# A change to a kernel

A Trainium2 kernel in raw Bass. Each change is traced through the code before it is run; then its result is given, and at the end why.

## The inputs

From the reference program:

~~~python
D_MODEL = 2048
BATCH = 1
SEQ = 256
DEPTH = 2
N_MIXERS = 2
POOL_WINDOWS = (2, 4, 8, 16)
N_POOL_GROUPS = len(POOL_WINDOWS)
POOL_GROUP = D_MODEL // N_POOL_GROUPS
RET_HEADS = 8
RET_QK_DIM = D_MODEL
RET_V_DIM = 2 * D_MODEL
RET_HEAD_QK = RET_QK_DIM // RET_HEADS
RET_HEAD_V = RET_V_DIM // RET_HEADS
RET_CHUNK = 128
ROPE_BASE = 10000.0
D_FF = 4 * D_MODEL
N_POOL_LAYERS = (DEPTH + 1) // 2
N_RET_LAYERS = DEPTH // 2
EPS = 1e-6
ADA_SCALE = 0.5
kernel_name = 'hybrid_pool_retention_adaln_trunk'
_drawn_inputs = setup_inputs
def setup_inputs(seed: int = 0) -> dict:
    key = jax.random.key(seed)
    ks = jax.random.split(key, 13)
    D = D_MODEL
    nrm = jax.random.normal
    x = nrm(ks[0], (BATCH, SEQ, D), jnp.float32)
    c = nrm(ks[1], (BATCH, D), jnp.float32)
    ada_w = nrm(ks[2], (DEPTH, 2, D, 3 * D), jnp.float32) * (ADA_SCALE * D ** -0.5)
    ada_b = nrm(ks[3], (DEPTH, 2, 3 * D), jnp.float32) * 0.02
    norm_g = 1.0 + 0.05 * nrm(ks[4], (DEPTH, 2, D), jnp.float32)
    pool_w = nrm(ks[5], (N_POOL_LAYERS, N_POOL_GROUPS, POOL_GROUP, POOL_GROUP), jnp.float32) * POOL_GROUP ** -0.5
    pool_scale = 1.0 + 0.1 * nrm(ks[6], (N_POOL_LAYERS, D), jnp.float32)
    ret_w_in = nrm(ks[7], (N_RET_LAYERS, D, 2 * RET_QK_DIM + 2 * RET_V_DIM), jnp.float32) * D ** -0.5
    ret_w_out = nrm(ks[8], (N_RET_LAYERS, RET_V_DIM, D), jnp.float32) * RET_V_DIM ** -0.5
    mlp_w1 = nrm(ks[9], (DEPTH, D, D_FF), jnp.float32) * D ** -0.5
    mlp_w2 = nrm(ks[10], (DEPTH, D_FF, D), jnp.float32) * D_FF ** -0.5
    final_g = 1.0 + 0.05 * nrm(ks[11], (D,), jnp.float32)
    return {'x': x, 'c': c, 'ada_w': ada_w, 'ada_b': ada_b, 'norm_g': norm_g,
            'pool_w': pool_w, 'pool_scale': pool_scale, 'ret_w_in': ret_w_in, 'ret_w_out': ret_w_out,
            'mlp_w1': mlp_w1, 'mlp_w2': mlp_w2, 'final_g': final_g}
def setup_inputs(seed=0):
    import zlib
    import numpy as np
    out = dict(_drawn_inputs(seed))
    spreads = {}
    factors = {}
    for name, (base, spread) in spreads.items():
        noise = np.random.default_rng([zlib.crc32(name.encode()), seed]).standard_normal(out[name].shape)
        drawn = base * np.exp(spread * noise) if base else spread * noise
        out[name] = __import__('jax').numpy.asarray(drawn.astype(out[name].dtype))
    for name, factor in factors.items():
        out[name] = (out[name] * factor).astype(out[name].dtype)
    return out
~~~

## The kernel

This version passes the check below. Parts that the changes do not touch are left out, as marked.

~~~python
from contextlib import ExitStack
import numpy as np
import concourse.bass as bass
from concourse import mybir
ALU = mybir.AluOpType
ACT = mybir.ActivationFunctionType
AX_X = mybir.AxisListType.X
F32 = mybir.dt.float32
F32R = mybir.dt.float32r
P = 128
D = 2048
S = 256
TT = S // P
KT = D // P
FF = 4 * D
NB = 512
CH = 8
CK = KT // CH
RING = 4
LEAD = RING
AW = 1024
SEG = KT * D // AW
# ... lines 23 to 28 left out
R_UNITS = 16
UNIT = {
# ... lines 31 to 33 left out
    "k": dict(U=1, E=1, RO=1),
    "g": dict(U=1, E=1),
# ... lines 36 to 42 stand in the diff
    def add(self, **more):
        for k, v in more.items():
            self.n[k] += v
    def unit(self, kind):
        self.add(**UNIT[kind])
    def of(self, k):
        per = self.per.get(k, 0)
        return self.n[k] if self.reg is None or per == 0 else self.reg * per + self.n[k]
    def enter(self, reg, per):
        self.reg, self.per, self.kept = reg, per, dict(self.n)
    def leave(self, trips):
        for k in self.NAMES:
            seen = self.n[k] - self.kept[k]
            assert seen <= self.per.get(k, 0), (k, seen, self.per)
            self.n[k] = self.kept[k] + trips * self.per.get(k, 0)
        self.reg, self.per = None, {}
# ... lines 59 to 73 stand in the diff
}
PE_STEPS = {1: {4: ["T rot"]}, 2: {3: ["T rot"]}, 3: {1: [("scores", 0)]}, 4: {3: [("weigh", 0)]},
# ... lines 76 to 83 left out
DVE_STEPS = {3: {1: [("probs", 0)]}, 4: {3: [("norm", 0)]}, 5: {1: [("probs", 1)], 3: [("lo", 0)]},
# ... lines 85 to 87 left out
def program(nc, x_in, c_in, ada_w, ada_b, norm_g, pool_w, pool_scale, ret_w_in, ret_w_out, mlp_w1, mlp_w2,
            final_g, ident_in, cos_in, sin_in, decay_in, rcount_in, out):
    with ExitStack() as ctx:
        def sb(name, shape, dt=F32):
            return ctx.enter_context(nc.sbuf_tensor(name, shape, dt))
        def sem(name):
            return ctx.enter_context(nc.semaphore(name))
        raw = sb("raw", [P, RING, CK, NB])
        w_hi = sb("w_hi", [P, RING, CK, NB], F32R)
# ... lines 97 to 103 stand in the diff
        a_hi = sb("a_hi", [P, KT, S], F32R)
        a_lo = sb("a_lo", [P, KT, S], F32R)
        gate = sb("gate", [P, D])
        ev = sb("ev", [P, 2, TT, NB])
# ... lines 108 to 115 stand in the diff
        cond = sb("cond", [P, KT])
        rcount = sb("rcount", [P, 4, 16])
# ... lines 118 to 125 left out
        y_var = sb("y_var", [P, TT])
        y_rstd = sb("y_rstd", [P, TT])
# ... lines 128 to 134 stand in the diff
        rot_b = scratch[:, 1536:2048]
        rot = scratch[:, 2048:3072].rearrange("p (t n) -> p t n", t=TT)
# ... lines 137 to 143 left out
        acc = [[ctx.enter_context(nc.psum_tensor(f"acc{p}{t}", [P, NB], F32)) for t in range(TT)] for p in range(2)]
        tb = [ctx.enter_context(nc.psum_tensor(f"tb{i}", [P, NB], F32)) for i in range(2)]
        mod_ps = ctx.enter_context(nc.psum_tensor("mod_ps", [P, NB], F32))
        score_ps = ctx.enter_context(nc.psum_tensor("score_ps", [P, NB], F32))
        raw_in = [sem(f"raw_in{i}") for i in range(RING)]
        ada_in = [sem(f"ada_in{i}") for i in range(RING)]
# ... lines 150 to 156 stand in the diff
        out_done = sem("out_done")
        rows_zero = sem("rows_zero")
        ones_set = sem("ones_set")
        half_set = sem("half_set")
        cond_rows = sem("cond_rows")
        setup_T = sem("setup_transposed")
        setup_col = sem("setup_columns")
# ... lines 164 to 169 left out
        tevac = sem("tr_bank_evacuated")
        tlo = sem("tr_bank_split")
        mul_done = sem("gated")
        x_added = sem("x_added")
# ... lines 174 to 181 left out
        z_rstd = sem("y_rstd_done")
        z_mul = sem("z_gated")
# ... lines 184 to 196 stand in the diff
        ms_done = sem("meansq_done")
# ... lines 198 to 211 left out
        def _(sp):
# ... lines 213 to 238 left out
            def unit(kind, source, seg, a0, count):
                behind = {c: [] for c in range(CH)}
                for j in range(count):
                    step = next(s for s in range(CH) if count * (s + 1) // CH > j)
                    behind[min(CH - 1, step + 2)].append(a0 + j)
                for c in range(CH):
                    load_chunk(c, source(c))
                    for a in behind[c]:
                        load_ada(seg, a)
                n.unit(kind)
            def rows_of(weights, col):
                return lambda c: weights[c * CK * P:(c + 1) * CK * P, col].rearrange("(k p) n -> p k n", p=P)
            def group_rows_of(weights, g, block_):
                grouped = weights.rearrange("(g k p) n -> g p k n", k=KT, p=P)
# ... lines 253 to 263 stand in the diff
                load_ada(0, a, True)
            for t in range(TT):
                sp.dma_start(x[:, t, :], x_in[0, t * P:(t + 1) * P, :]).then_inc(x_loaded, 16)
# ... lines 267 to 286 left out
                    def group(g, seg):
                        for u in range(M_UNITS):
                            if u < 4:
                                source = rows_of(mlp_w1[layer], bass.ds(g * (4 * NB) + u * NB, NB))
                            else:
                                source = group_rows_of(mlp_w2[layer], g, u - 4)
                            unit(M_KINDS[u], source, seg, sum(spread[:u]), spread[u])
# ... lines 294 to 300 left out
            def retention():
                with sp.Fori(0, 2) as r:
                    n.enter(r, R_ROUND)
                    for i, kind in enumerate(R_KINDS):
# ... lines 305 to 307 left out
                        else:
                            if kind in "qk":
                                col = r * (2 * NB) + (D * (kind == "k") + pair * NB)
                            else:
# ... lines 312 to 318 stand in the diff
            mlp(1)
            for t in range(TT):
                sp.wait_ge(o_ready, t + 1)
                sp.dma_start(out[0, t * P:(t + 1) * P, :], x[:, t, :]).then_inc(out_done, 16)
            sp.wait_ge(out_done, 16 * TT)
        @block.tensor
        def _(pe):
# ... lines 326 to 335 left out
            def unit(kind, pair, hooks, lhs, ready):
                for c in range(CH):
                    pe.wait_ge(lo_ready, n.of("U") * CH + (c + 1))
                    ready(c)
                    if c == 0:
                        pe.wait_ge(evac, (n.of("E") - 1) * TT)
                    chunk(c, *lhs, pair, c == 0, c == CH - 1)
                    for hook in hooks.get(c, []):
                        hook()
                n.unit(kind)
            def transposes(source, split):
                for b in range(2):
                    pe.wait_ge(tevac, n.of("TB") + (b - 1))
                    pe.wait_ge(tlo, n.of("TL"))
                    for j in range(2):
                        for t in range(TT):
                            m = 2 * b + j
                            tr = nc.tensor.transpose(tb[b][:, j * S + t * P:j * S + (t + 1) * P],
# ... lines 354 to 409 stand in the diff
                if f < 2 and n.of("TL"):
                    pe.wait_ge(tlo, n.of("TL"))
                for j in range(2):
                    for t in range(TT):
                        k = 2 * f + j
                        tr = nc.tensor.matmul(tb[f % 2][:, j * S + t * P:j * S + (t + 1) * P],
                                              x[:, t, k * P:(k + 1) * P], diag[:, t, :], start=True, stop=True)
                tr.then_inc(tr_done, 1)
                n.add(TB=1)
            def norm(banks=KT // 2):
                pe.wait_ge(diag_ready, n.of("NO") + 1)
                for f in range(banks):
                    norm_fill(f)
# ... lines 423 to 444 stand in the diff
                        pe.wait_ge(p_lo, gi + 1)
                        if gi >= 2:
# ... lines 447 to 457 stand in the diff
                norm(2)
                n.add(HT=CH)
                for first, trips, plan in MLP_PLAN[layer]:
                    spread, what = plan
                    def group():
                        split0, ada0 = n.of("TL"), n.of("AD")
                        for u in range(M_UNITS):
# ... lines 465 to 470 stand in the diff
                                    transposes(lambda t: ev[:, pair, t, :], True)
                                hooks[2] = [transpose_squares]
                            if u < 4:
                                unit("m1", u % 2, hooks, (h_hi, h_lo), ready_h)
# ... lines 475 to 484 stand in the diff
                        with pe.Fori(0, trips) as r:
                            n.enter(r, mlp_round(plan))
# ... lines 487 to 508 left out
            def transpose_rotated():
                pe.wait_ge(rot_done, n.of("RO") * TT)
                transposes(lambda t: rot[:, t, :], False)
            def transpose_z():
                pe.wait_ge(z_done, n.of("Y"))
# ... lines 514 to 521 stand in the diff
                    split0 = n.of("TL")
                    for i, kind in enumerate(R_KINDS):
                        hooks = {}
                        for c, steps in PE_STEPS.get(i, {}).items():
# ... lines 526 to 537 stand in the diff
            mlp(1)
        @block.scalar
        def _(act):
# ... lines 541 to 548 left out
            def steps(hooks):
                for s in range(CH):
                    if s < CH - LEAD:
                        hi(s + LEAD)
                    elif not (ending[0]):
                        hi(s + LEAD - CH, 1)
                    for hook in hooks.get(s, []):
                        hook()
# ... lines 557 to 585 left out
            def norm_bank(f):
                if f == 0:
                    act.wait_ge(gain_ready, n.n["NO"] + 1)
                if f >= 2:
                    act.wait_ge(h_ready, n.n["HT"] + f - 1)
# ... lines 591 to 616 stand in the diff
            for c in range(LEAD):
                hi(c)
# ... lines 619 to 653 stand in the diff
                                hooks = {f - 3: [lambda f=f: norm_bank(f)] for f in range(3, KT // 2)}
# ... lines 655 to 660 left out
                            if u > 4:
                                def block_squares(u=u):
# ... lines 663 to 668 stand in the diff
                            if u < 4:
                                if u < 2:
                                    act.wait_ge(x_added, (n.of("XA") - (1 - u)) * TT)
# ... lines 672 to 682 left out
                    if trips == 1:
                        group(layer == 1 and first == 3)
# ... lines 685 to 691 stand in the diff
                squares(3)
            def retention():
# ... lines 694 to 698 left out
                with act.Fori(0, 2) as r:
                    n.enter(r, R_ROUND)
                    for i, kind in enumerate(R_KINDS):
                        hooks = {s: [lambda what=w, i=i: step(what, i) for w in ws]
                                 for s, ws in ACT_STEPS.get(i, {}).items()}
                        if i > 12:
                            def block_squares(i=i):
# ... lines 706 to 711 stand in the diff
                            act.wait_ge(x_added, (n.of("XA") - (1 - i)) * TT)
                        elif i in (2, 8):
                            act.wait_ge(rot_done, (n.of("RO") - 1) * TT)
                        elif i in (3, 9):
                            act.wait_ge(rot_done, n.of("RO") * TT)
# ... lines 717 to 724 left out
            def step(what, i):
# ... lines 726 to 737 left out
                else:
                    act.wait_ge(z_mul, n.of("Y") * TT)
                    act.wait_ge(z_rstd, n.of("Y"))
                    for t in range(TT):
                        z = nc.scalar.activation(ybuf[:, t, :], ybuf[:, t, :], ACT.Copy, scale=y_rstd[:, t:t + 1])
# ... lines 743 to 752 stand in the diff
            act.wait_ge(rstd_done, 5)
            for t in range(TT):
                nc.scalar.activation(x[:, t, :], x[:, t, :], ACT.Copy, scale=rstd[:, t:t + 1]).then_inc(xn_done, 1)
        @block.vector
        def _(dve):
            n = Count()
            def lo(c, ahead=0):
                dve.wait_ge(hi_ready, (n.of("U") + ahead) * CH + (c + 1))
                nc.vector.tensor_tensor(w_lo[:, c % RING], raw[:, c % RING], w_hi[:, c % RING].bitcast(F32),
                                        ALU.subtract).then_inc(lo_ready, 1)
            def ada(a, shared=False):
# ... lines 764 to 769 stand in the diff
                    nc.vector.scalar_tensor_tensor(out=part, in0=ada_raw[:, a % RING], scalar=cond[:, k:k + 1],
                                                   in1=part, op0=ALU.mult, op1=ALU.add).then_inc(ada_done, 1)
                else:
                    nc.vector.tensor_scalar(part, ada_raw[:, a % RING], cond[:, k:k + 1], None,
                                            ALU.mult).then_inc(ada_done, 1)
                n.add(AD=1)
                if a == SEG - (2 if shared else 1):
                    n.add(SG=1)
            def ada_even(a0, a1):
                for a in range(a0, a1, 2):
                    ada(a, True)
            def ada_round():
                return n.of("SG") * (SEG // RING)
            def steps(hooks, a0, count, end=False):
                done = 0
                for s in range(CH):
                    if s < CH - LEAD:
                        lo(s + LEAD)
                    elif not end:
                        lo(s + LEAD - CH, 1)
                    while done < count * (s + 1) // CH:
                        ada(a0 + done)
# ... lines 792 to 809 stand in the diff
                    dve.wait_ge(evac, n.of("E") * TT + (t + 1))
                    nc.vector.tensor_tensor(ev[:, p, t, :], ev[:, p, t, :], gate[:, blk],
                                            ALU.mult).then_inc(mul_done, 1)
# ... lines 813 to 840 left out
            def split_h(f):
# ... lines 842 to 847 left out
                                        h_hi[:, 2 * f:2 * f + 2, :].bitcast(F32), ALU.subtract).then_inc(h_ready, 1)
# ... lines 849 to 879 stand in the diff
            for gi, w in enumerate(WINDOWS):
                h = h32[:, 4 * gi:4 * gi + 4, :]
                cur, at, s = h, 0, 1
                at = 0
                while s < w:
# ... lines 885 to 895 left out
                own()
# ... lines 897 to 935 stand in the diff
                for f in range(3):
                    split_h(f)
                for first, trips, plan in MLP_PLAN[layer]:
                    spread, what = plan
                    def group(r, end):
                        for u in range(M_UNITS):
                            hooks = {}
                            if first == 0 and u == 0:
                                hooks = {f - 3: [lambda f=f: split_h(f)] for f in range(3, KT // 2)}
                            if 1 <= u <= 4:
                                def lower(u=u):
# ... lines 947 to 962 stand in the diff
                        with dve.Fori(0, trips) as r:
# ... lines 964 to 1011 left out
            def retention():
# ... lines 1013 to 1021 stand in the diff
                    for i, kind in enumerate(R_KINDS):
                        hooks = {s: [lambda w=w: step(w, r) for w in ws] for s, ws in DVE_STEPS.get(i, {}).items()}
                        if i in (1, 7):
# ... lines 1025 to 1038 stand in the diff
                diagonals()
            mlp(0)
# ... lines 1041 to 1050 left out
        def _(pool):
            n = Count()
            def inverse_root():
                pool.wait_ge(ms_done, n.n["NO"] + 1)
                nc.gpsimd.tensor_tensor(rstd[:], meansq[:], minus_half[:], ALU.pow).then_inc(rstd_done, 1)
                n.add(NO=1)
            nc.gpsimd.memset(rows[:], 0.0).then_inc(rows_zero, 1)
            nc.gpsimd.memset(ones[:], 1.0).then_inc(ones_set, 1)
            nc.gpsimd.memset(minus_half[:], -0.5).then_inc(half_set, 1)
            pool.wait_ge(half_set, 1)
            for _ in range(3):
# ... lines 1062 to 1070 left out
    ident = np.eye(P, dtype=np.float32)
# ... lines 1072 to 1084 left out
    return dict(ident=ident, cos=by_token(np.cos(ang)), sin=by_token(np.sin(ang)),
                decay=decay.astype(np.float32), rcount=np.ascontiguousarray(rcount.astype(np.float32)))
def kernel(**inputs):
# ... lines 1088 to 1094 left out
    for name, a in data.items():
        arrays[f"in_{name}"] = a
        args.append(nc.dram_tensor(f"in_{name}", a.shape, mybir.dt.from_np(a.dtype), kind="ExternalInput").ap())
# ... lines 1098 to 1101 left out
~~~

## The check

Each version is built for the chip and then run in the instruction-level simulator with its race detector on. The run must end, and the outputs must be finite and agree with the reference within bounds. A version can fail by a data race, a semaphore race, a deadlock, NaN or inf, wrong values, a read of memory that it has not written, or a refusal by the build. The simulator fills memory that was never written with NaN and refuses most reads of bytes that still belong to an earlier tile.

## Change 1, to the kernel above

~~~diff
--- before.py
+++ after.py
@@ -36,7 +36,7 @@
     "v": dict(U=1, E=1),
 }
 class Count:
-    NAMES = ("U", "E", "SQ", "XA", "RO", "TB", "TL", "SC", "Y", "AD", "AP", "SH", "SG", "CS", "GB", "NO", "HT", "SB")
+    NAMES = ("U", "E", "SQ", "XA", "RO", "TB", "TL", "SC", "Y", "AD", "AP", "SG", "RM", "TR", "TS", "CS", "GB", "NO", "HT", "SB")
     def __init__(self):
         self.n = {k: 0 for k in self.NAMES}
         self.reg, self.per = None, {}
@@ -59,15 +59,16 @@
 M_KINDS = ["m1"] * 4 + ["m2"] * 4
 PAIR = ["q", "k", "g", "v", "g", "v"]
 R_KINDS = PAIR * 2 + ["m2"] * 4
-ADA_GATE_NOW = ([5, 5, 5, 5, 4, 4, 4, 0], "now")
-ADA_COL = ([4] * 8, "col")
+ADA_GATE_NOW = ([4, 6, 6, 6, 5, 5, 0, 0], "now")
+ADA_COL = ([5, 5, 5, 5, 4, 4, 4, 0], "col")
 ADA_GATE_KEPT = ([5, 5, 5, 5, 4, 4, 4, 0], "kept")
 ADA_NONE = ([0] * 8, None)
+ADA_RET = [3] * 2 + [2] * 13 + [0]
 M_ROUND = dict(U=8, E=8, SQ=4, XA=4, TB=8, TL=8, SB=3)
-R_ROUND = dict(U=16, E=20, XA=4, RO=4, TB=16, TL=8, SC=4, Y=4, AD=SEG, SG=1, CS=1, SB=3)
+R_ROUND = dict(U=16, E=20, XA=4, RO=4, TB=16, TL=8, SC=4, Y=4, AD=SEG, SG=1, RM=1, TR=1, TS=1, CS=1, SB=3)
 def mlp_round(plan):
     spread, what = plan
-    return dict(M_ROUND, AD=sum(spread), SG=1 if what else 0, CS=1 if what == "col" else 0)
+    return dict(M_ROUND, AD=sum(spread), **(dict(SG=1, RM=1, TR=1, TS=1, CS=1) if what == "col" else {}))
 MLP_PLAN = {
     0: [(0, 1, ADA_GATE_NOW), (1, 2, ADA_COL), (3, 1, ADA_GATE_KEPT)],
     1: [(0, 1, ADA_GATE_NOW), (1, 2, ADA_NONE), (3, 1, ADA_NONE)],
@@ -97,7 +98,10 @@
         w_lo = sb("w_lo", [P, RING, CK, NB], F32R)
         ada_raw = sb("ada_raw", [P, RING, AW])
         ada_acc = sb("ada_acc", [P, D])
-        ada_row = sb("ada_row", [P, 2, NB])
+        seg_row = sb("seg_row", [P, NB])
+        bias_row = sb("bias_row", [P, NB])
+        scale_row = sb("scale_row", [P, NB])
+        col_rows = sb("col_rows", [KT, P])
         x = sb("x", [P, TT, D])
         h_hi = sb("h_hi", [P, KT, S], F32R)
         h_lo = sb("h_lo", [P, KT, S], F32R)
@@ -108,8 +112,7 @@
         ident = sb("ident", [P, P])
         ones = sb("ones", [P, P])
         diag = sb("diag", [P, TT, P])
-        rows = sb("rows", [P, 3, P])
-        bias_col = sb("bias_col", [P, 8, KT])
+        rows = sb("rows", [P, 2, P])
         norm_col = sb("norm_col", [P, 4, KT])
         mod_col = sb("mod_col", [P, 8, KT])
         gain_col = sb("gain_col", [P, 4, KT])
@@ -128,7 +131,6 @@
         scratch = sb("scratch", [P, 8192 + 384])
         h32 = scratch[:, 0:4096].rearrange("p (k t) -> p k t", k=KT)
         win = [scratch[:, 4096 + 1024 * i:5120 + 1024 * i].rearrange("p (k t) -> p k t", k=4) for i in range(2)]
-        layer_scale = scratch[:, 6144:8192]
         hbuf = [scratch[:, 512 * i:512 * (i + 1)].rearrange("p (k t) -> p k t", k=2) for i in range(2)]
         ybuf = scratch[:, 0:1024].rearrange("p (t n) -> p t n", t=TT)
         rot_a = scratch[:, 1024:1536]
@@ -150,7 +152,7 @@
         x_loaded = sem("x_loaded")
         rows_in = sem("rows_loaded")
         const_in = sem("const_loaded")
-        bias_in = sem("gate_bias_loaded")
+        bias_in = sem("bias_row_loaded")
         ret_in = sem("ret_tables_loaded")
         scale_in = sem("layer_scale_loaded")
         final_in = sem("final_g_loaded")
@@ -184,13 +186,13 @@
         z_done = sem("z_scaled")
         ada_done = sem("ada_done")
         ada_pe = sem("ada_rows_multiplied")
-        row_ready = sem("ada_row_ready")
-        row_half = sem("ada_row_half_summed")
-        col_mm = sem("col_summed")
+        row_mm = sem("row_summed")
+        row_biased = sem("row_biased")
+        row_ready = sem("seg_row_ready")
+        col_rows_in = sem("col_rows_in")
+        col_T = sem("col_transposed")
         col_used = sem("mod_col_ready")
-        gate_mm = sem("gate_summed")
-        gate_ready = sem("gate_ready")
-        gate_part = sem("gate_part")
+        gate_in = sem("gate_in")
         gain_ready = sem("gain_ready")
         ssq_done = sem("ssq_done")
         ssum_done = sem("ssum_done")
@@ -253,11 +255,8 @@
                 return lambda c: grouped[bass.ds(g, 1), :, c * CK:(c + 1) * CK,
                                          block_ * NB:(block_ + 1) * NB].rearrange("g p k n -> p (g k) n")
             sp.wait_ge(rows_zero, 1)
-            sp.dma_start(rows[0:KT, 2, :], c_in.rearrange("b (k p) -> (b k) p", p=P)).then_inc(rows_in, 16)
-            sp.dma_start(rows[0:64, 1, :], norm_g.rearrange("i s (k p) -> (i s k) p", p=P)).then_inc(rows_in, 16)
-            bias_rows = ada_b.rearrange("i s (j p) -> (i s) j p", p=P)
-            for i in range(4):
-                sp.dma_start(rows[2 * KT * i:2 * KT * (i + 1), 0, :], bias_rows[i, 0:2 * KT, :]).then_inc(rows_in, 16)
+            sp.dma_start(rows[0:KT, 1, :], c_in.rearrange("b (k p) -> (b k) p", p=P)).then_inc(rows_in, 16)
+            sp.dma_start(rows[0:64, 0, :], norm_g.rearrange("i s (k p) -> (i s k) p", p=P)).then_inc(rows_in, 16)
             sp.dma_start(ident[:], ident_in).then_inc(const_in, 16)
             sp.dma_start(rcount[:], rcount_in).then_inc(const_in, 16)
             for a in range(RING):
@@ -312,7 +311,7 @@
                                 col = r * (GROUP_HEADS * NB) + (2 * D + 2 * D * (kind == "g") +
                                                                 (2 * pair + (w - 2) // 2) * NB)
                             source = rows_of(ret_w_in[0], bass.ds(col, NB))
-                        unit(kind, source, (3, r), 2 * i, 2)
+                        unit(kind, source, (3, r), sum(ADA_RET[:i]), ADA_RET[i])
                 n.leave(2)
             mlp(0)
             retention()
@@ -354,56 +353,41 @@
                                                      source(t)[:, m * P:(m + 1) * P], ident[:])
                     tr.then_inc(tr_done, 1)
                 n.add(TB=2, TL=2 if split else 0)
-            def mod_bank_free():
-                if n.n["CS"]:
-                    pe.wait_ge(col_used, n.of("CS"))
-                if n.n["GB"]:
-                    pe.wait_ge(gate_ready, n.of("GB"))
-            def ada_rows(seg, a0, a1):
+            def row_blocks(bank, b0, b1, start):
+                for b in range(b0, b1):
+                    mm = nc.tensor.matmul(bank[32 * b:32 * b + 32, :], ones[:, 0:32],
+                                          ada_acc[:, b * NB:(b + 1) * NB], start=start, stop=True)
+                mm.then_inc(row_mm, 1)
+                n.add(RM=1)
+            def shared_rows(seg, a0, a1):
+                bank = (mod_ps, score_ps)[seg % 2]
                 for a in range(a0 + 1, a1, 2):
-                    k = a % KT
-                    if k == 1 and n.n["AP"]:
-                        pe.wait_ge(row_ready, n.n["AP"] // CH)
+                    k, half = a % KT, a // KT
+                    if a == 1 and seg == 4:
+                        pe.wait_ge(row_ready, 3)
+                    elif a == 1 and seg >= 2:
+                        pe.wait_ge(col_used, seg - 1)
                     pe.wait_ge(ada_in[a % RING], (seg * (SEG // RING) + a // RING + 1) * 16)
-                    for j in range(2):
-                        mm = nc.tensor.matmul(score_ps[32 * j:32 * j + 1, :], cond[:, k:k + 1],
-                                              ada_raw[:, a % RING, j * NB:(j + 1) * NB], start=k == 1,
-                                              stop=k == KT - 1)
+                    for b in (2 * half, 2 * half + 1):
+                        mm = nc.tensor.matmul(bank[32 * b:32 * b + 32, :], cond[:, k:k + 1].to_broadcast([P, 32]),
+                                              ada_raw[:, a % RING, b % 2 * NB:(b % 2 + 1) * NB], start=k == 1,
+                                              stop=False)
                     mm.then_inc(ada_pe, 1)
                     n.add(AP=1)
-            def column_sums(shared=False):
-                pe.wait_ge(ada_done, n.of("AD"))
-                if shared:
-                    pe.wait_ge(row_ready, n.n["AP"] // CH)
-                mod_bank_free()
-                for j in range(2):
-                    if j and shared:
-                        mm.then_inc(row_half, 1)
-                        pe.wait_ge(row_half, n.n["SH"] + 1)
-                        n.add(SH=1)
-                    for k in range(KT):
-                        if k // 4 % 2 == j:
-                            mm = nc.tensor.matmul(mod_ps[:, k:k + 1], ada_acc[:, k * P:(k + 1) * P], ones[:, 0:1],
-                                                  start=True, stop=not shared)
-                            if shared:
-                                mm = nc.tensor.matmul(mod_ps[:, k:k + 1],
-                                                      ada_row[32 * j:32 * j + 1, k // 8, k % 4 * P:(k % 4 + 1) * P],
-                                                      ones[32 * j:32 * j + 1, 0:1], start=False, stop=True)
-                mm.then_inc(col_mm, 1)
+                    if k == KT - 1:
+                        n.add(AD=CH)
+                        pe.wait_ge(ada_done, n.n["AD"])
+                        row_blocks(bank, 2 * half, 2 * half + 2, False)
+            def row_sum(b0, b1, chunks):
+                pe.wait_ge(ada_done, chunks)
+                pe.wait_ge(row_ready, n.of("TR"))
+                pe.wait_ge(col_used, n.of("CS"))
+                row_blocks(mod_ps, b0, b1, True)
+                n.add(TR=1)
+            def column(bank):
+                pe.wait_ge(col_rows_in, 16 * (n.of("CS") + 1))
+                nc.tensor.transpose(bank[:, 0:KT], col_rows[:], ident[0:KT, 0:KT]).then_inc(col_T, 1)
                 n.add(CS=1)
-            def gate_sum(b, chunks, shared=False):
-                pe.wait_ge(ada_done, chunks)
-                if shared:
-                    pe.wait_ge(row_ready, n.n["AP"] // CH)
-                mod_bank_free()
-                mm = nc.tensor.matmul(mod_ps[:], ones[:], ada_acc[:, b * NB:(b + 1) * NB], start=True,
-                                      stop=not shared)
-                if shared:
-                    at = 32 * (b % 2)
-                    mm = nc.tensor.matmul(mod_ps[:], ones[at:at + 1, :], ada_row[at:at + 1, b // 2, :],
-                                          start=False, stop=True)
-                mm.then_inc(gate_mm, 1)
-                n.add(GB=1)
             def norm_fill(f):
                 if n.of("TB") >= 2:
                     pe.wait_ge(tevac, n.of("TB") - 1)
@@ -423,22 +407,24 @@
                 n.add(NO=1)
             pe.wait_ge(const_in, 32)
             pe.wait_ge(cond_rows, 1)
-            for i in range(3):
+            for i in range(2):
                 tr = nc.tensor.transpose(tb[0][:, i * P:(i + 1) * P], rows[:, i, :], ident[:])
             tr.then_inc(setup_T, 1)
             pe.wait_ge(ones_set, 1)
             pe.wait_ge(setup_col, 1)
-            for seg in range(2):
-                ada_rows(seg, 0, SEG)
-                n.add(AD=SEG // 2)
-                column_sums(True)
-            norm()
-            ada_rows(2, 0, SEG)
-            n.add(AD=SEG // 2)
-            for b in range(4):
-                gate_sum(b, n.n["AD"], True)
+            shared_rows(0, 0, SEG)
+            shared_rows(1, 0, 16)
+            column(mod_ps)
+            shared_rows(1, 16, SEG)
+            shared_rows(2, 0, 8)
+            column(score_ps)
+            norm(2)
+            for f in range(2, KT // 2):
+                shared_rows(2, 4 + 2 * f, 6 + 2 * f)
+                norm_fill(f)
+            shared_rows(2, 20, SEG)
             for gi in range(4):
-                ada_rows(3, gi * CH, (gi + 1) * CH)
+                shared_rows(3, gi * CH, (gi + 1) * CH)
                 for c in (2 * gi, 2 * gi + 1):
                     pe.wait_ge(lo_ready, c + 1)
                     if c == 2 * gi:
@@ -447,11 +433,11 @@
                             pe.wait_ge(evac, (gi - 1) * TT)
                     chunk(c, a_hi, a_lo, gi % 2, c == 2 * gi, c == 2 * gi + 1)
             n.add(U=1, E=4)
-            n.add(AD=SEG // 2)
-            column_sums(True)
-            ada_rows(4, 0, SEG)
-            n.add(AD=SEG // 2)
-            column_sums(True)
+            shared_rows(4, 0, 12)
+            column(score_ps)
+            shared_rows(4, 12, SEG)
+            column(mod_ps)
+            n.add(TR=5)
             def ready_h(c):
                 pe.wait_ge(h_ready, n.n["HT"] - CH + c + 1)
             def mlp(layer):
@@ -465,6 +451,11 @@
                             hooks = {}
                             if first == 0 and u == 0:
                                 hooks = {f - 2: [lambda f=f: norm_fill(f)] for f in range(2, KT // 2)}
+                            if what == "now" and u in (4, 6):
+                                b = u - 4
+                                hooks[0] = [lambda b=b: row_sum(b, b + 2, ada0 + SEG // 4 * (b + 2))]
+                            elif what and what != "now" and u == 7:
+                                hooks[0] = [lambda: row_sum(0, 4, n.of("AD"))]
                             if 1 <= u <= 4:
                                 def transpose_squares(pair=(u - 1) % 2):
                                     pe.wait_ge(sq_done, n.of("SQ") * TT)
@@ -475,10 +466,8 @@
                             else:
                                 unit("m2", u % 2, hooks, (a_hi, a_lo), lambda c: pe.wait_ge(tlo, split0 + (c + 1)))
                             n.add(AD=spread[u])
-                            if what == "now" and u >= 4:
-                                gate_sum(u - 4, ada0 + (SEG // 2 if u < 6 else SEG))
                         if what == "col":
-                            column_sums()
+                            column(mod_ps)
                     if trips == 1:
                         group()
                     else:
@@ -514,8 +503,6 @@
                 transposes(lambda t: ybuf[:, t, :], True)
             def retention():
                 norm()
-                for b in range(4):
-                    gate_sum(b, n.of("AD"))
                 n.add(HT=CH)
                 with pe.Fori(0, 2) as r:
                     n.enter(r, R_ROUND)
@@ -526,12 +513,14 @@
                             hooks[c] = [transpose_rotated if s == "T rot" else transpose_z if s == "T z" else
                                         (lambda s=s, i=i: scores(s[1]) if s[0] == "scores" else weigh((i - 1) % 2))
                                         for s in steps]
+                        if i == R_UNITS - 1:
+                            hooks[0] = [lambda: row_sum(0, 4, n.of("AD"))]
                         if kind == "m2":
                             unit(kind, i % 2, hooks, (a_hi, a_lo), lambda c: pe.wait_ge(tlo, split0 + (c + 1)))
                         else:
                             unit(kind, i % 2, hooks, (h_hi, h_lo), ready_h)
-                        n.add(AD=2)
-                    column_sums()
+                        n.add(AD=ADA_RET[i])
+                    column(mod_ps)
                 n.leave(2)
             mlp(0)
             retention()
@@ -591,26 +580,36 @@
                 norm_evac(f, hbuf[f % 2])
                 if f == KT // 2 - 1:
                     n.add(HT=CH)
-            def ada_rows():
-                n.add(AP=CH)
-                act.wait_ge(ada_pe, n.n["AP"])
-                half = n.n["AP"] // CH % 2 ^ 1
-                for j in range(2):
-                    row = nc.scalar.activation(ada_row[32 * j:32 * j + 1, half, :], score_ps[32 * j:32 * j + 1, :],
-                                               ACT.Copy)
-                row.then_inc(row_ready, 1)
-            def load_gate_bias(seg):
-                row = ada_b.rearrange("i s k -> (i s) k")[seg:seg + 1, 2 * D:3 * D]
-                act.dma_start(gate[:], row.to_broadcast([P, D])).then_inc(bias_in, 16)
-            load_gate_bias(0)
-            act.dma_start(layer_scale, pool_scale.to_broadcast([P, D])).then_inc(scale_in, 16)
-            act.wait_ge(rows_in, 16 * 6)
-            nc.scalar.activation(rows[:, 2, :], rows[:, 2, :], ACT.Silu).then_inc(cond_rows, 1)
+            def by_block(row):
+                return row.rearrange("(b o n) -> b o n", b=4, o=1).to_broadcast([4, 32, NB])
+            def load_bias(norm_, part):
+                row = ada_b.rearrange("i s (j k) -> (i s) j k", j=3)[norm_, bass.ds(part, 1), :]
+                act.dma_start(bias_row[:], by_block(row.rearrange("j k -> (j k)"))).then_inc(bias_in, 16)
+            def send_column():
+                act.wait_ge(row_ready, n.of("TR") + 1)
+                if n.n["CS"]:
+                    act.wait_ge(col_T, n.of("CS"))
+                act.dma_start(col_rows[:], seg_row[0:P:32, :].rearrange("p (m c) -> p m c", m=4)).then_inc(
+                    col_rows_in, 16)
+                n.add(TR=1, CS=1)
+            def send_gate(b0, b1):
+                act.wait_ge(row_ready, n.of("TR") + 1)
+                if n.n["XA"]:
+                    act.wait_ge(x_added, n.n["XA"] * TT)
+                for b in range(b0, b1):
+                    row = seg_row[32 * b:32 * b + 1, :].rearrange("p (o n) -> p o n", o=1).to_broadcast([1, P, NB])
+                    act.dma_start(gate[:, b * NB:(b + 1) * NB], row).then_inc(gate_in, 16)
+                n.add(TR=1)
+            load_bias(0, 0)
+            act.dma_start(scale_row[:], by_block(pool_scale.rearrange("a k -> (a k)"))).then_inc(scale_in, 16)
+            act.wait_ge(rows_in, 16 * 2)
+            nc.scalar.activation(rows[:, 1, :], rows[:, 1, :], ACT.Silu).then_inc(cond_rows, 1)
             act.wait_ge(x_loaded, 16 * TT)
             for b in range(4):
                 squares(b)
-            for half in range(4):
-                ada_rows()
+            for seg in range(2):
+                send_column()
+                load_bias(0, seg + 1)
             act.wait_ge(gain_ready, 1)
             for f in range(KT // 2):
                 norm_evac(f, h32[:, 2 * f:2 * f + 2, :])
@@ -619,35 +618,33 @@
             for gi in range(4):
                 act.wait_ge(p_ready, gi + 1)
                 nc.scalar.activation(a_hi[:, 4 * gi:4 * gi + 4, :], win[(gi + 1) % 2], ACT.Copy).then_inc(p_hi, 1)
-                if gi % 2:
-                    ada_rows()
+            send_gate(0, 4)
+            load_bias(1, 0)
             for gi in range(4):
                 if gi < 2:
                     hi(LEAD + 2 * gi)
                     hi(LEAD + 2 * gi + 1)
-                if gi == 3:
-                    ada_rows()
                 act.wait_ge(w_used, 2 * gi + 2)
                 if gi >= 2:
                     act.wait_ge(x_added, (gi - 1) * TT)
                 evacuate(gi % 2, ACT.Copy, ev[:, gi % 2])
-                if gi == 0:
-                    ada_rows()
             act.wait_ge(x_added, 4 * TT)
             n.add(XA=4)
-            load_gate_bias(1)
             for b in range(4):
                 squares(b)
-            for half in range(2):
-                ada_rows()
+            send_column()
+            load_bias(1, 1)
             for c in range(LEAD):
                 hi(c, 1)
             n.add(U=1)
+            send_column()
+            load_bias(1, 2)
             def mlp(layer):
                 for f in range(3):
                     norm_bank(f)
                 for first, trips, plan in MLP_PLAN[layer]:
-                    def group(end):
+                    what = plan[1]
+                    def group(end, r=None):
                         for u in range(M_UNITS):
                             hooks = {}
                             if first == 0 and u == 0:
@@ -663,6 +660,12 @@
                                     act.wait_ge(x_added, n.of("XA") * TT)
                                     squares(u - 5)
                                 hooks[2] = [block_squares]
+                            if what == "now" and u in (4, 6):
+                                hooks.setdefault(4, []).append(lambda b=u - 4: send_gate(b, b + 2))
+                                if u == 6 and layer == 0:
+                                    hooks[4].append(lambda: load_bias(2, 0))
+                            elif what == "col" and u == 7:
+                                hooks[4] = [send_column, lambda: load_bias(2, r + 1)]
                             ending[0] = end and u == M_UNITS - 1
                             steps(hooks)
                             unit_done()
@@ -685,7 +688,7 @@
                     else:
                         with act.Fori(0, trips) as r:
                             n.enter(r, mlp_round(plan))
-                            group(False)
+                            group(False, r)
                         n.leave(trips)
             def between():
                 act.wait_ge(x_added, n.of("XA") * TT)
@@ -706,6 +709,8 @@
                                 act.wait_ge(x_added, n.of("XA") * TT)
                                 squares(i - 13)
                             hooks[2] = [block_squares]
+                        if i == R_UNITS - 1:
+                            hooks[4] = [send_column, lambda: load_bias(3, r + 1)]
                         steps(hooks)
                         unit_done()
                         if i < 2:
@@ -743,10 +748,10 @@
                     z.then_inc(z_done, 1)
             mlp(0)
             between()
-            load_gate_bias(2)
+            send_gate(0, 4)
+            load_bias(3, 0)
             retention()
             between()
-            load_gate_bias(3)
             act.dma_start(final_gain, final_g.rearrange("(a n) -> a n", a=1).to_broadcast([P, D])).then_inc(final_in, 16)
             mlp(1)
             between()
@@ -764,6 +769,8 @@
                 k, half = a % KT, a // KT
                 if k:
                     dve.wait_ge(ada_done, n.of("AD"))
+                elif shared and n.n["SG"]:
+                    dve.wait_ge(row_mm, 2 * n.n["SG"] + half - 1)
                 dve.wait_ge(ada_in[a % RING], (ada_round() + (a // RING + 1)) * 16)
                 part = ada_acc[:, half * AW:(half + 1) * AW]
                 if k:
@@ -792,18 +799,29 @@
                         done += 1
                     for hook in hooks.get(s, []):
                         hook()
-            def columns(index):
-                dve.wait_ge(col_mm, n.of("CS") + 1)
-                nc.vector.tensor_tensor(mod_col[:, index, :].rearrange("p s k -> p (s k)"), mod_ps[:, 0:KT],
-                                        bias_col[:, index, :].rearrange("p s k -> p (s k)"),
-                                        ALU.add).then_inc(col_used, 1)
-                n.add(CS=1)
-            def gate_block(b):
-                blk = gate[:, b * NB:(b + 1) * NB]
-                dve.wait_ge(gate_mm, n.of("GB") + 1)
-                dve.wait_ge(bias_in, 16 * (n.of("GB") // 4 + 1))
-                nc.vector.tensor_tensor(blk, mod_ps[:], blk, ALU.add).then_inc(gate_ready, 1)
-                n.add(GB=1)
+            def take_rows(b0, b1, layer_scale=False):
+                part = slice(32 * b0, 32 * b1)
+                dve.wait_ge(row_mm, n.of("RM") + 1)
+                dve.wait_ge(bias_in, 16 * (n.of("TS") + 1))
+                if n.n["CS"]:
+                    dve.wait_ge(col_rows_in, 16 * n.of("CS"))
+                if n.n["GB"]:
+                    dve.wait_ge(gate_in, 16 * n.of("GB"))
+                row = nc.vector.tensor_tensor(seg_row[part, :], (score_ps if n.n["TS"] in (1, 3) else mod_ps)[part, :],
+                                              bias_row[part, :], ALU.add)
+                if layer_scale:
+                    row.then_inc(row_biased, 1)
+                    dve.wait_ge(scale_in, 16)
+                    dve.wait_ge(row_biased, 1)
+                    row = nc.vector.tensor_tensor(seg_row[:], seg_row[:], scale_row[:], ALU.mult)
+                row.then_inc(row_ready, 1)
+                n.add(RM=1, TR=1)
+                if b1 == 4:
+                    n.add(TS=1)
+            def take_column(index, bank=mod_ps):
+                dve.wait_ge(col_T, n.of("CS"))
+                nc.vector.tensor_copy(mod_col[:, index, :].rearrange("p s k -> p (s k)"),
+                                      bank[:, 0:KT]).then_inc(col_used, 1)
             def add_block(p, b):
                 blk = slice(b * NB, (b + 1) * NB)
                 for t in range(TT):
@@ -849,31 +867,39 @@
                 if f == KT // 2 - 1:
                     n.add(HT=CH)
             dve.wait_ge(setup_T, 1)
-            nc.vector.tensor_copy(bias_col[:].rearrange("p s k -> p (s k)"), tb[0][:, 0:P])
-            nc.vector.tensor_copy(norm_col[:].rearrange("p s k -> p (s k)"), tb[0][:, P:P + 4 * KT])
-            nc.vector.tensor_copy(cond[:], tb[0][:, 2 * P:2 * P + KT]).then_inc(setup_col, 1)
+            nc.vector.tensor_copy(norm_col[:].rearrange("p s k -> p (s k)"), tb[0][:, 0:4 * KT])
+            nc.vector.tensor_copy(cond[:], tb[0][:, P:P + KT]).then_inc(setup_col, 1)
             dve.wait_ge(setup_col, 1)
+            def take_shared(layer_scale=False):
+                n.add(RM=1)
+                take_rows(0, 4, layer_scale)
             ada_even(0, 16)
             mean_square()
             ada_even(16, 24)
             diagonals()
             ada_even(24, SEG)
-            columns(slice(0, 1))
-            ada_even(0, SEG)
-            columns(slice(1, 2))
+            ada_even(0, 8)
+            take_shared()
+            n.add(CS=1)
+            ada_even(8, 16)
+            take_column(slice(0, 1), mod_ps)
+            ada_even(16, SEG)
+            ada_even(0, 4)
+            take_shared()
+            n.add(CS=1)
+            ada_even(4, 8)
+            take_column(slice(1, 2), score_ps)
             gains()
             for c in range(LEAD):
                 lo(c)
             n.add(TB=CH)
             pool_count = [0]
-            gate_chunks = iter(range(0, SEG, 2))
+            even_chunks = iter(list(range(8, SEG, 2)) + list(range(0, 20, 2)))
             def pool_op(ins, behind=1):
                 ins.then_inc(pool_step, 1)
                 pool_count[0] += 1
                 for _ in range(behind):
-                    a = next(gate_chunks, None)
-                    if a is not None:
-                        ada(a, True)
+                    ada(next(even_chunks), True)
             def own():
                 dve.wait_ge(pool_step, pool_count[0])
             dve.wait_ge(tevac, CH)
@@ -897,39 +923,38 @@
                 pool_op(nc.vector.tensor_tensor(p[:, :, :w], cur[:, :, :w], rcount[:, :, :w], ALU.mult), 1)
                 own()
                 nc.vector.tensor_tensor(p[:, :, :w], p[:, :, :w], h[:, :, :w], ALU.subtract).then_inc(p_ready, 1)
-                ada_next = next(gate_chunks, None)
-                if ada_next is not None:
-                    ada(ada_next, True)
+                ada(next(even_chunks), True)
                 dve.wait_ge(p_hi, gi + 1)
                 nc.vector.tensor_tensor(a_lo[:, 4 * gi:4 * gi + 4, :], p,
                                         a_hi[:, 4 * gi:4 * gi + 4, :].bitcast(F32), ALU.subtract).then_inc(p_lo, 1)
                 dve.wait_ge(p_lo, gi + 1)
-            for a in gate_chunks:
+            for a in even_chunks:
                 ada(a, True)
-            dve.wait_ge(scale_in, 16)
-            for b in range(4):
-                gate_block(b)
-                dve.wait_ge(gate_ready, b + 1)
-                blk = slice(b * NB, (b + 1) * NB)
-                nc.vector.tensor_tensor(gate[:, blk], gate[:, blk], layer_scale[:, blk], ALU.mult).then_inc(gate_part, 1)
-            dve.wait_ge(gate_part, 4)
-            for g in range(2):
-                ada_even(CH * g, CH * (g + 1))
-                lo(LEAD + 2 * g)
-                lo(LEAD + 2 * g + 1)
+            take_shared(True)
+            n.add(GB=4)
+            for c in range(LEAD, CH):
+                a = 20 + 2 * (c - LEAD)
+                ada_even(a, a + 2)
+                lo(c)
+            dve.wait_ge(gate_in, 16 * 4)
             for gi in range(4):
                 add_block(gi % 2, gi)
                 n.add(E=1, XA=1)
-                if gi < 2:
-                    ada_even(CH * (gi + 2), CH * (gi + 3))
-            columns(slice(2, 3))
+                a = (28 + 2 * gi) % SEG
+                ada_even(a, a + 2)
             mean_square()
-            ada_even(0, 8)
+            ada_even(4, 8)
+            take_shared()
+            n.add(CS=1)
+            ada_even(8, 12)
             diagonals()
-            ada_even(8, SEG)
+            take_column(slice(2, 3), score_ps)
+            ada_even(12, SEG)
             for c in range(LEAD):
                 lo(c, 1)
-            columns(slice(3, 4))
+            take_shared()
+            n.add(CS=1)
+            take_column(slice(3, 4), mod_ps)
             n.add(U=1)
             def mlp(layer):
                 gains()
@@ -947,16 +972,25 @@
                                     for b in range(2):
                                         lower_T(4 * (u - 1) + 2 * b, b)
                                 hooks[2] = [lower]
+                            if what == "now" and u in (4, 6):
+                                def take_gate(b=u - 4):
+                                    take_rows(b, b + 2)
+                                    n.add(GB=2)
+                                hooks.setdefault(2, []).append(take_gate)
+                            elif what and what != "now" and u == 7:
+                                hooks[2] = [lambda: take_rows(0, 4)]
                             steps(hooks, sum(spread[:u]), spread[u], end and u == M_UNITS - 1)
                             if u >= 4:
                                 if what == "now":
-                                    gate_block(u - 4)
-                                    dve.wait_ge(gate_ready, n.of("GB"))
+                                    dve.wait_ge(gate_in, 16 * n.of("GB"))
                                 add_block(u % 2, u - 4)
                             n.unit(M_KINDS[u])
                         n.add(SB=3)
                         if what == "col":
-                            columns(bass.ds(r + 4, 1))
+                            n.add(CS=1)
+                            take_column(bass.ds(r + 4, 1))
+                        elif what == "kept":
+                            n.add(GB=4)
                     if trips == 1:
                         group(0, layer == 1 and first == 3)
                     else:
@@ -1013,9 +1047,7 @@
                 gains()
                 for f in range(KT // 2):
                     split_h(f)
-                for b in range(4):
-                    gate_block(b)
-                dve.wait_ge(gate_ready, n.of("GB"))
+                dve.wait_ge(gate_in, 16 * n.of("GB"))
                 dve.wait_ge(ret_in, 48)
                 with dve.Fori(0, 2) as r:
                     n.enter(r, R_ROUND)
@@ -1025,14 +1057,17 @@
                             hooks.setdefault(4, []).append(lambda: n.add(TB=2))
                         if i in (2, 8):
                             hooks.setdefault(3, []).append(lambda: n.add(TB=2))
-                        steps(hooks, 2 * i, 2)
+                        if i == R_UNITS - 1:
+                            hooks[2] = [lambda: take_rows(0, 4)]
+                        steps(hooks, sum(ADA_RET[:i]), ADA_RET[i])
                         if kind in ("q", "k"):
                             rotate(i % 2, i)
                         elif kind == "m2":
                             add_block(i % 2, i - 12)
                         n.unit(kind)
                     n.add(SB=3)
-                    columns(bass.ds(r + 6, 1))
+                    n.add(CS=1)
+                    take_column(bass.ds(r + 6, 1))
                 n.leave(2)
             def between():
                 mean_square()
~~~

### Trace

1. The hunks in order.
   - Counter names: `SH` goes; `RM`, `TR`, `TS` come.
   - Spreads: `ADA_GATE_NOW`, `ADA_COL`, the new `ADA_RET`, and the per-round counts.
   - SBUF: `ada_row`, `bias_col`, `layer_scale` and one block of `rows` go; `seg_row`, `bias_row`, `scale_row`, `col_rows` come.
   - Semaphores: `row_mm`, `row_biased`, `row_ready`, `col_rows_in`, `col_T`, `gate_in` replace the column and gate sums.
   - SP: two setup loads instead of six; retention loads follow `ADA_RET`.
   - PE: `shared_rows`, `row_sum`, `column` in `mod_ps` and `score_ps`; `norm(2)` and then fills interleaved with segment 2.
   - ACT: DMAs for bias, column and gate.
   - DVE: `take_rows`, `take_column`, and a new order of even chunks, drawn from `even_chunks`.

2. Spreads and space. `[4,6,6,6,5,5,0,0]` sums to 32, `[5,5,5,5,4,4,4,0]` to 31 plus 0, which needs checking against SEG = 16·2048/1024 = 32. Adding again: 5·4 = 20, 4·3 = 12, total 32. `ADA_RET` is 6 + 26 + 0 = 32. All agree. SBUF grows by 3·2048 + 512 bytes and loses 4096 + 512 + 512, a net 1536 bytes per partition; the total cannot be formed from the printed lines.

3. Operands. `bank[32 * b:32 * b + 32, :]` starts at 0, 32, 64 or 96 and fills 512 fp32, one bank. The Trainium skill's PSUM page says `first_mm` clears the bank only on the quadrants written, so the `start=k == 1` of block 1 leaves block 0's bits alone. The later `row_blocks(..., False)` adds on the same quadrant and columns. The DMA from `seg_row[0:P:32, :]` steps partitions in dim 0 only, and the gate broadcast repeats inside one partition. The DMA sides have different ranks ([4,4,128] against [16,128]); the printed lines do not show whether the builder objects, so no finding rests on it.

4. Segment 0. DVE runs `ada_even(0, 16)`, `(16, 24)`, `(24, SEG)`: 16 chunks, `ada_done` = 16, SG = 1. PE at a = 15 has AD = 8 and waits for 8; at a = 31 it waits for 16. `row_mm` reaches 2. DVE starts segment 1 at a = 0 with `row_mm >= 2*1 + 0 - 1 = 1`, which is the read of accumulator half 0. After `ada_even(0, 8)`, `take_shared` sets RM = 1 and waits for `row_mm >= 2` and `bias_in >= 16`, then posts `row_ready` = 1.

5. First column. ACT's `send_column` waits for `row_ready >= 1` and starts the DMA; `load_bias(0, 1)` follows the same wait, so `bias_row` is free. PE runs `shared_rows(1, 0, 16)` in `score_ps`, which needs `ada_done >= 24`. DVE reaches 16 + 4 + 4 = 24 with `ada_even(8, 16)`, before `take_column` waits for `col_T >= 1`. Is there a cycle? No: `column(mod_ps)` then waits only for `col_rows_in >= 16`.

6. Second column. DVE runs `ada_even(16, SEG)` (`ada_done` = 32, SG = 2), then `ada_even(0, 4)` of segment 2, whose a = 0 waits for `row_mm >= 3`, already posted at a = 15 of segment 1. `take_shared` waits for `row_mm >= 4`; PE posts it at a = 31 with `ada_done >= 32`. PE then enters `shared_rows(2, 0, 8)`, where a = 1 waits for `col_used >= 1`, posted by the first `take_column`. DVE runs `ada_even(4, 8)` and waits for `col_T >= 2`, which `column(score_ps)` posts. Up to here the exchange closes. At this point `ada_done` = 16 + 16 + 4 = 36: chunks 0, 2, 4 and 6 of segment 2.

7. Next on DVE: `gains()`, then `lo(c)` for c = 0..3, then only definitions, `n.add(TB=CH)`, and `dve.wait_ge(tevac, CH)` with CH = 8. The following code is the window loop, the first place where `next(even_chunks)` is drawn. The list begins with `range(8, SEG, 2)`, so chunk 8 of segment 2 runs on DVE only after that wait. When does `tevac` reach 8?

8. `norm_fill` waits for `tevac` against its count TB (`pe.wait_ge(tevac, n.of("TB") - 1)`) and adds one TB per bank; ACT's `norm_evac` runs once per bank, `for f in range(KT // 2)`. `norm_evac`'s own increment is left out, but PE's waits tie `tevac` to filled banks. The setup transposes into `tb[0]` post `setup_T` and add no TB. So 8 needs all eight fills, with f = 7 among them. DVE may stop even earlier: `lo(0)` waits for `hi_ready >= 1`, and ACT emits `hi(c)` for c in `range(LEAD)` only after all eight `norm_evac` calls.

9. Next on PE: `norm(2)` fills banks 0 and 1, then the loop pairs `shared_rows(2, 4 + 2 * f, 6 + 2 * f)` with `norm_fill(f)`.
   - f = 2: range 8 to 10, a = 9, then fill 2.
   - f = 3: a = 11, then fill 3.
   - f = 4: a = 13, then fill 4.
   - f = 5: range 14 to 16, a = 15, so k = KT - 1. `n.add(AD=CH)` makes AD = 32 + 8 = 40, and `pe.wait_ge(ada_done, 40)` comes before `norm_fill(5)`.

10. Can `ada_done` reach 40 there? DVE stands at 36. The missing four are chunks 8, 10, 12 and 14 of segment 2, all behind `tevac >= 8` and behind `lo(0)`. Those need `norm_fill(7)`, which stands after PE's wait for 40. The increments of `ada_done` are in `ada` on DVE alone; PE's chunks post `ada_pe`. So PE waits for DVE, DVE for ACT's evacuations, and ACT for PE's fills 5, 6 and 7. The ring may close the cycle sooner: a = 12 takes slot 0, still holding chunk 8, which DVE has not read, so a = 13 at f = 4 may never load. SP's release lines are left out, and the finding does not need them.

11. Does another engine or a reorder break the cycle? The waits sit in each engine's own program, and the Trainium skill's PSUM page calls the VectorE and ScalarE queues strict FIFO. PE may pull a weight load ahead, but matmuls stay in program order, and `norm_fill(5)` is a matmul behind an explicit wait. Before the change, PE ran the whole `norm()` ahead of `ada_rows(2, 0, SEG)`, so no fill depended on DVE's segment 2 chunks. Now three do.

12. The remaining places. `next(even_chunks)` has 12 + 10 = 22 entries and no default; the visible draws are 4 after the `rcount` op and 4 after `p_ready`, and the shift steps of windows 2, 4, 8, 16 add at least some of the rest. The deciding lines 885 to 895 are left out, so overrun is undecided. Later, segment 3's a = 1 waits for `col_used >= 2` before reusing `score_ps`, which closes. The `now` path sends `row_sum(0, 2)` after units 0 to 3, with 4 + 6 + 6 + 6 = 22 chunks, above the 16 it needs.

13. Weighing. The rank-mismatched DMAs and the chunk count are open possibilities at build, resting on unseen matter. The cycle at f = 5 is certain on every schedule: `ada_done` stops at 36 while PE demands 40 before the fills that DVE's `tevac >= 8` needs. It comes early, before any later fault could show. The forecast is a deadlock.

Verdict before the run: it deadlocks (chance of passing: 3 in 100).

### Result

The version deadlocked.

~~~text
DeadlockException: Deadlock detected!
simulate(): machine quiescent with 69 timeline(s) still parked — deadlock:
  core 0 I-13093: parked on SemWait { wait: SyncWait { sync_type: semaphore, id: 127, ant_name: Some("tr_bank_filled"), wait_mode: sem_ge_imm, wait_value: Some(5), wait_reg: None }, receive_overhead_ns: 8 }
  core 0 I-16799: parked on SemWait { wait: SyncWait { sync_type: semaphore, id: 122, ant_name: Some("hi_ready"), wait_mode: sem_ge_imm, wait_value: Some(1), wait_reg: None }, receive_overhead_ns: 7 }
[cut]
~~~

## Trying a fix

Step 10 found it, in its earlier form: `tr_bank_filled` at 5 is ACT awaiting fill f = 4, behind PE's a = 13; `hi_ready` at 1 is DVE's `lo(0)`. The rest is cut. Fills 4 to 7 must precede a = 13; a = 9 and 11 may stay interleaved.

~~~diff
--- before.py
+++ after.py
@@ -421,7 +421,8 @@
             norm(2)
             for f in range(2, KT // 2):
-                shared_rows(2, 4 + 2 * f, 6 + 2 * f)
+                if f < 4:
+                    shared_rows(2, 4 + 2 * f, 6 + 2 * f)
                 norm_fill(f)
-            shared_rows(2, 20, SEG)
+            shared_rows(2, 12, SEG)
             for gi in range(4):
                 shared_rows(3, gi * CH, (gi + 1) * CH)
~~~

Fills 4 to 7 then wait only for evacuations, so ACT reaches `hi(0)`, DVE passes `lo` and `tevac >= 8`, and draws chunk 8, which frees the slot for chunk 12. Chunks 9 to 31 are still taken once each, so counts and space stay. The later row, gate and column waits balance when recounted. The left-out SP order is the main risk: `lo(4)` now follows segment 3's chunk 20. Chance of passing: 72 in 100.

The patched version passed the check.

The pass confirms that fills 4 to 7 no longer wait for segment 2's chunks from 13 on and that the left-out SP order, which the forecast named as a risk, admits the schedule; the patched version was not run on a chip. The patch cures the fault. It gives up the overlap of fills 4 to 7 with a = 13, 15, 17 and 19 and keeps that of fills 2 and 3. No other printed place needs mending.

## Why change 1 failed

The rule, from the code: a wait must not stand ahead of work its producer needs. Before the change `norm()` ran complete ahead of segment 2, so the `lo` and `tevac` waits on DVE were safe. Between fills 3 and 4, PE has just two waits: a bank evacuation already posted, and the load of a = 13. A chip would hang too (not run), since these increments never come.

The trace in hindsight. Steps 7 to 10 decided it. Step 13 is false in "The cycle at f = 5 is certain": the stop came at f = 4, and PE never reached the wait for 40. Step 10's "fills 5, 6 and 7" should be fills 4 to 7, and step 11's "Now three do" should be four, counting the fills that depend on segment 2 chunks DVE never reaches. Step 10's aside on a = 13 had the right place, though its reason rests on left-out SP lines. The count of 36 holds. Step 8's early stop at `lo(0)` is confirmed. The DMA ranks and the 22 chunk draws, left open in steps 3 and 12, stopped neither the build nor the patched version, which keeps both.

To carry over. When work that needs another engine's progress is interleaved into a loop that ran alone, list every wait that engine meets before supplying it, and replay ring slots by chunk number to find the first trip that stalls.
